# A change to a kernel

A Trainium2 kernel in Tile for eight cores. Each change is traced through the code before it is run; then its result is given, and at the end why.

## The inputs

From the reference program:

~~~python
D_MODEL = 1024
BATCH = 1
SEQ = 512
DEPTH = 2
N_MEM = 256
N_A_LAYERS = DEPTH // 2
N_B_LAYERS = DEPTH - N_A_LAYERS
QBLOCK = 128
TOK_HEADS = 12
HEAD_DIM = 64
MEM_HEADS = 4
MEM_HEAD_DIM = 64
TOK_WIDTH = TOK_HEADS * HEAD_DIM
MEM_WIDTH = MEM_HEADS * MEM_HEAD_DIM
MIX_WIDTH = TOK_WIDTH + MEM_WIDTH
MLA_Q_RANK = 256
MLA_KV_RANK = 128
MLA_NOPE = 64
MLA_ROPE = 32
MLA_V = HEAD_DIM
ROPE_THETA = 10000.0
MLA_IN = MLA_Q_RANK + MLA_KV_RANK + MLA_ROPE + MEM_WIDTH
NSA_GROUPS = 2
NSA_HPG = TOK_HEADS // NSA_GROUPS
NSA_BRANCHES = 3
CMP_LEN = 32
CMP_STRIDE = 16
CMP_HIDDEN = 256
SEL_LEN = 64
SEL_TOPK = 16
WINDOW = 512
NSA_IN = TOK_WIDTH + TOK_HEADS * NSA_BRANCHES + MEM_WIDTH
NSA_KV = NSA_BRANCHES * 2 * NSA_GROUPS * HEAD_DIM
D_FF = 2816
DN_ALPHA = (2 * DEPTH) ** 0.25
DN_BETA = (8 * DEPTH) ** -0.25
LN_EPS = 1e-5
RMS_EPS = 1e-6
NEG = -1e30
FORCE_BONUS = 1e4
kernel_name = "yoco_mla_nsa_macaron_deepnorm_mem"
_drawn_inputs = setup_float32
def setup_float32(seed: int = 0) -> dict:
    key = jax.random.key(0)
    ks = jax.random.split(key, 20)
    def nrm(k, shape, fan_in, gain=1.0):
        return jax.random.normal(k, shape, jnp.float32) * (gain * fan_in ** -0.5)
    def gain(k, shape):
        return 1.0 + 0.02 * jax.random.normal(k, shape, jnp.float32)
    return {
        "x": jax.random.normal(ks[0], (BATCH, SEQ, D_MODEL), jnp.float32),
        "mem": jax.random.normal(ks[1], (BATCH, N_MEM, D_MODEL), jnp.float32),
        "ln_g": gain(ks[2], (DEPTH, 3, D_MODEL)),
        "ln_b": 0.02 * jax.random.normal(ks[3], (DEPTH, 3, D_MODEL), jnp.float32),
        "ffn_w_gu": nrm(ks[4], (DEPTH, 2, D_MODEL, 2 * D_FF), D_MODEL),
        "ffn_w_down": nrm(ks[5], (DEPTH, 2, D_FF, D_MODEL), D_FF, DN_BETA),
        "w_mem_kv": nrm(ks[6], (DEPTH, D_MODEL, 2 * MEM_WIDTH), D_MODEL),
        "w_out": nrm(ks[7], (DEPTH, MIX_WIDTH, D_MODEL), MIX_WIDTH, DN_BETA),
        "mla_w_in": nrm(ks[8], (N_A_LAYERS, D_MODEL, MLA_IN), D_MODEL),
        "mla_q_norm_g": gain(ks[9], (N_A_LAYERS, MLA_Q_RANK)),
        "mla_kv_norm_g": gain(ks[10], (N_A_LAYERS, MLA_KV_RANK)),
        "mla_w_uq": nrm(ks[11], (N_A_LAYERS, MLA_Q_RANK, TOK_HEADS * (MLA_NOPE + MLA_ROPE)), MLA_Q_RANK),
        "mla_w_ukv": nrm(ks[12], (N_A_LAYERS, MLA_KV_RANK, TOK_HEADS * (MLA_NOPE + MLA_V)), MLA_KV_RANK),
        "nsa_w_in": nrm(ks[13], (N_B_LAYERS, D_MODEL, NSA_IN), D_MODEL),
        "nsa_w_kv": nrm(ks[14], (D_MODEL, NSA_KV), D_MODEL),
        "cmp_pos": 0.1 * jax.random.normal(ks[15], (2, CMP_LEN, HEAD_DIM), jnp.float32),
        "cmp_w1": nrm(ks[16], (2, CMP_LEN * HEAD_DIM, CMP_HIDDEN), CMP_LEN * HEAD_DIM),
        "cmp_b1": 0.02 * jax.random.normal(ks[17], (2, CMP_HIDDEN), jnp.float32),
        "cmp_w2": nrm(ks[18], (2, CMP_HIDDEN, HEAD_DIM), CMP_HIDDEN),
    }
def setup_float32(seed=0):
    import zlib
    import numpy as np
    out = dict(_drawn_inputs(seed))
    spreads = {}
    factors = {'mla_q_norm_g': 8.0,
     'mla_kv_norm_g': 8.0,
     'cmp_pos': 5.886,
     'cmp_b1': 28.247,
     'mem': 3.036,
     'w_mem_kv': 2.87}
    for name, (base, spread) in spreads.items():
        noise = np.random.default_rng([zlib.crc32(name.encode()), seed]).standard_normal(out[name].shape)
        drawn = base * np.exp(spread * noise) if base else spread * noise
        out[name] = __import__('jax').numpy.asarray(drawn.astype(out[name].dtype))
    for name, factor in factors.items():
        out[name] = (out[name] * factor).astype(out[name].dtype)
    return out
def setup_inputs():
    return {k: jnp.asarray(v).astype(jnp.bfloat16) for k, v in setup_float32(0).items()}
~~~

## The kernel

This version passes the check below. Parts that the changes do not touch are left out, as marked.

~~~python
import math
from contextlib import contextmanager
import ml_dtypes
import numpy as np
from concourse import bass, mybir
from concourse.libnrt import (
    PhysicalAddress,
    get_dma_mask_from_physical,
    logical_to_physical_core_id,
)
BF = mybir.dt.bfloat16
FH = mybir.dt.float16
F32 = mybir.dt.float32
I32 = mybir.dt.int32
ACT = mybir.ActivationFunctionType
OP = mybir.AluOpType
AX = mybir.AxisListType
BF_NP = ml_dtypes.bfloat16
ALPHA = 4.0 ** 0.25
LN_EPS = 1e-5 / (ALPHA * ALPHA)
RMS_EPS = 1e-6
NEG = -1e30
AHEAD = 3
PREWARM = 32
LEAD = 10.0
FUSE = ('down',)
def input_shard_spec():
    return {
        "mla_w_uq": (None, None, ("core_b", "hbm")),
        "mla_w_ukv": (None, None, ("core_b", "hbm")),
        "ffn_w_down": (None, None, ("core_b", "hbm"), None),
    }
def alibi_slopes(n):
    def pow2(k):
        start = 2.0 ** (-8.0 / k)
        return [start ** (i + 1) for i in range(k)]
    c = 2 ** math.floor(math.log2(n))
    s = pow2(c) + pow2(2 * c)[0::2][: n - c]
    return np.asarray(s, np.float32)
def consts():
    q = np.arange(128)
    key = np.arange(256)
# ... lines 43 to 84 left out
def route(arm, xor, avoid=0):
    base = arm.logical - arm.logical % 8
    rank = arm.logical % 8
    dst = logical_to_physical_core_id(base + (rank ^ xor), arm.node_id_4 & 1, trn_type="TRN2")
    mask = get_dma_mask_from_physical(arm.pa.phys, dst) & ~avoid
    pa = PhysicalAddress.from_phys(dst)
    return rank, pa.rid, pa.pnc, mask
def low(mask, n):
    found = [e for e in range(16) if mask >> e & 1][:n]
    assert len(found) == n
    return sum(1 << e for e in found)
LINK = {1: 0.85, 2: 1.25, 4: 1.45}
NBANKS = 7
FILLS = 4
FILL_LIFE = 4.0
TICK = 3.0
ENTRY = 3800
def _shape_of(shape, pattern, sizes):
    def parse(side):
        out, group = [], None
        for tok in side.replace("(", " ( ").replace(")", " ) ").split():
            if tok == "(":
                group = []
            elif tok == ")":
                out.append(group)
                group = None
            elif group is None:
                out.append([tok])
            else:
                group.append(tok)
        return out
    lhs, rhs = (parse(x) for x in pattern.split("->"))
    dims = dict(sizes)
    for group, size in zip(lhs, shape):
        unknown = [n for n in group if n not in dims]
        known = math.prod(dims[n] for n in group if n in dims)
        if unknown:
            dims[unknown[0]] = size // known
    return tuple(math.prod(dims[n] for n in group) for group in rhs)
class T:
    def __init__(self, shape, dt, make, key=None, gen=0, bufs=1, psum=False, group=None):
        self.shape, self.dt, self.make = tuple(shape), dt, make
        self.key, self.gen, self.bufs, self.psum, self.group = key, gen, bufs, psum, group
        self.dead = False
        self.real, self.users, self.writes, self.reads = None, [], [], []
    def get(self):
        if self.real is None:
            self.real = self.make()
        return self.real
    def __getitem__(self, idx):
        return V(self, (), self.shape, None)[idx]
class V:
    def __init__(self, base, chain, shape, box):
        self.base, self.chain, self.shape, self.box = base, chain, shape, box
    def __getitem__(self, idx):
        idx = idx if isinstance(idx, tuple) else (idx,)
        idx = idx + (slice(None),) * (len(self.shape) - len(idx))
        shape, box = [], []
        for i, n in zip(idx, self.shape):
            if isinstance(i, slice):
                lo, hi, step = i.indices(n)
                shape.append(max(0, -(-(hi - lo) // step)))
                box.append((lo, hi))
            else:
                box.append((i, i + 1))
        return V(self.base, self.chain + (("i", idx),), tuple(shape), self.box or tuple(box))
    def rearrange(self, pattern, **sizes):
        return V(self.base, self.chain + (("r", pattern, sizes),), _shape_of(self.shape, pattern, sizes), self.box)
    def bcast(self, axis, n):
        return V(self.base, self.chain + (("b", axis, n),), self.shape[:axis] + (n,) + self.shape[axis:], self.box)
    def resolve(self):
        x = self.base.get()
        for c in self.chain:
            if c[0] == "b":
                x = x.unsqueeze(c[1])
                x = x.broadcast_to([c[2] if i == c[1] else k for i, k in enumerate(x.shape)])
                continue
            x = x[c[1]] if c[0] == "i" else x.rearrange(c[1], **c[2])
        return x
def _meet(a, b):
    return all(x[0] < y[1] and y[0] < x[1] for x, y in zip(a, b))
def _real(x):
    return x.resolve() if isinstance(x, V) else x
class Op:
    def __init__(self, ways, outs, ins, lat):
        self.ways = ways
        self.eng = next(iter(ways)) if len(ways) == 1 else None
        self.dur = min(d for _, d in ways.values())
        self.outs, self.ins, self.lat = outs, ins, lat
        self.preds, self.succs, self.news, self.prio = {}, [], [], 0.0
        self.fill, self.until, self.fills = 0, None, []
        self.cols = int(self.dur / PE_COL)
class Recorder:
    GAP = {"PE": 0.17, "DVE": 0.15, "ACT": 0.17, "POOL": 0.2, "SP": 0.1}
    def __init__(self):
        self.ops, self.gens, self.lead, self.open = [], {}, 0.0, None
        self.filler = None
    def tile(self, pool, shape, dt, name, tag=None, bufs=None, psum=None, group=None, key=None):
        tag = tag or name
        kw = {} if bufs is None or psum is not None else {"bufs": bufs}
        make = lambda: pool.tile(shape, dt, tag=psum or tag, name=name, **kw)
        hist = self.gens.setdefault((id(pool), key or tag), [])
        t = T(shape, dt, make, (id(pool), key or tag), len(hist), bufs or 1, psum is not None, group)
        hist.append(t)
        return t
    def add(self, eng, emit, outs, ins, dur, lat=0.0):
        return self.add_any({eng: (emit, dur)}, outs, ins, lat)
    @contextmanager
    def fuse(self, kind):
        if kind not in FUSE:
            yield
            return
        self.open = []
        yield
        parts, self.open = self.open, None
        [eng] = {next(iter(p[0])) for p in parts}
        emits = [p[0][eng][0] for p in parts]
        def emit():
            for e in emits:
                e()
        def union(views):
            boxes = {}
            for v in views:
                box = boxes.get(v.base, v.box)
                boxes[v.base] = tuple((min(a, c), max(b, d)) for (a, b), (c, d) in zip(box, v.box))
            return [V(t, (), t.shape, box) for t, box in boxes.items()]
        self.add(eng, emit, union([v for p in parts for v in p[1]]), union([v for p in parts for v in p[2]]), sum(p[0][eng][1] for p in parts))
    def add_any(self, ways, outs, ins, lat=0.0):
        if self.open is not None:
            return self.open.append((ways, outs, ins))
        op = Op(ways, outs, ins, lat)
        eng = op.eng
        op.lead = self.lead
        for v, write in [(v, True) for v in outs] + [(v, False) for v in ins]:
            t = v.base
            if not t.users:
                op.news.append(t)
                hist = self.gens.get(t.key)
                if hist and t.gen >= t.bufs:
                    for u in hist[t.gen - t.bufs].users:
                        self._dep(op, u)
            for u, box, w in t.writes + (t.reads if write or t.psum else []):
                if u is op:
                    continue
                if not write and not w and eng and u.eng == eng:
                    continue
                if _meet(box, v.box) or (t.psum and (not eng or u.eng != eng or (w and write))):
                    self._dep(op, u)
            (t.writes if write else t.reads).append((op, v.box, write))
            if not t.users or t.users[-1] is not op:
                t.users.append(op)
        self.ops.append(op)
        if self.filler and eng != "PE" and not lat:
            for v in outs:
                n = math.prod(v.shape[1:])
                if not v.base.psum and v.base.dt in (FH, BF) and v.shape[0] == 128 and n >= 128:
                    self._spawn(v)
        return op
    def _spawn(self, v):
        n = math.prod(v.shape[1:])
        if n > 512:
            return
        for _ in range(FILLS):
            op = Op({"PE": (lambda: self.filler(v, n), n * PE_COL)}, [], [], 0.0)
            op.fill, op.lead = n, 0.0
            op.src = v.base
            on = self.ops[-1] if not self.ops[-1].fill else self.ops[-1].producer
            op.producer = on
            op.preds[on] = None
            on.fills.append(op)
            self.ops.append(op)
    def _dep(self, op, on):
        if on is not op and on not in op.preds:
            op.preds[on] = None
            on.succs.append(op)
    def _gap(self, a, b):
        if a.eng == b.eng and a.eng in ("PE", "POOL"):
            return a.lat
        return a.lat + self.GAP.get(a.eng, 0.17)
    def schedule(self):
        for op in reversed(self.ops):
            op.prio = op.dur + max((self._gap(op, s) + s.prio for s in op.succs), default=0.0)
        left = {op: len(op.preds) for op in self.ops}
        at = {op: 0.0 for op in self.ops}
        users_left = {}
        for op in self.ops:
            for v in {id(v.base): v.base for v in list(op.outs) + list(op.ins)}.values():
                if v.psum:
                    users_left[v] = users_left.get(v, 0) + 1
        engines = {e: [] for e in ("PE", "DVE", "ACT", "POOL", "SP")}
        free = dict.fromkeys(engines, 0.0)
        sp_next = 0
        sp_ops = [op for op in self.ops if op.eng == "SP"]
        for op in self.ops:
            if not left[op] and op.eng != "SP":
                for e in op.ways:
                    engines[e].append(op)
        banks = [0.0] * NBANKS
        held, order = {}, []
        sends_done = 0.0
        gate = {}
        done, recent, self.filled = 0, [], 0
        while done < len(self.ops):
            best = None
            for e, cand in engines.items():
                if e == "SP":
                    cand = [sp_ops[sp_next]] if sp_next < len(sp_ops) and not left[sp_ops[sp_next]] else []
                choice = None
                for op in cand:
                    t = max(at[op], free[e])
                    if op.fill:
                        if op.until is None:
                            op.until = at[op] + FILL_LIFE
                    need = sum(1 for n in op.news if n.psum)
                    if need:
                        if len(banks) < need:
                            continue
                        t = max(t, sorted(banks)[need - 1])
                    if e == "POOL" and op.lat:
                        t = max(t, sends_done)
                    if len(op.ways) > 1:
                        mine = t + op.ways[e][1]
                        if any(max(at[op], free[o]) + w[1] < mine for o, w in op.ways.items() if o != e):
                            continue
                    k = (t + (op.dur if op.fill else 0.0), -op.prio - op.lead + (1e6 - op.until if op.fill else 0.0))
                    if choice is None or k < choice[0]:
                        choice = (k, op, e)
                if choice and (best is None or choice[0] < best[0]):
                    best = choice
            if best is None:
                raise RuntimeError("no op can be placed")
            (t, _), op, op.eng = best
            op.emit, op.dur = op.ways[op.eng]
            if op.eng == "PE" and not op.fill and gate.get(op, -1.0) > free["PE"] - 0.12:
                op.dur += 0.11
            done += 1
            if op.fill:
                t -= op.dur
                while recent and recent[0][0] < t - TICK:
                    recent.pop(0)
                alive = t < op.until and not op.src.dead
                if alive and sum(n for _, n in recent) >= ENTRY:
                    at[op] = t + 0.15
                    done -= 1
                    continue
                if not alive:
                    engines["PE"].remove(op)
                    continue
                self.filled += 1
            if op.eng == "PE":
                recent.append((t, op.cols))
            for n in op.news:
                if n.psum:
                    banks.remove(min(banks))
            end = t + op.dur
            free[op.eng] = end
            if op.eng == "POOL" and op.lat:
                sends_done = end + op.lat
            if op.eng == "SP":
                sp_next += 1
            else:
                for e in op.ways:
                    engines[e].remove(op)
            order.append((t, len(order), op))
            for base in {id(v.base): v.base for v in list(op.outs) + list(op.ins)}.values():
                if base.psum:
                    users_left[base] -= 1
                    held[base] = max(held.get(base, 0.0), end)
                    if not users_left[base]:
                        banks.append(held[base] + 0.2)
            for n in op.news:
                if n.gen >= n.bufs:
                    self.gens[n.key][n.gen - n.bufs].dead = True
            for s in op.succs + op.fills:
                left[s] -= 1
                at[s] = max(at[s], end + self._gap(op, s))
                if op.eng != "PE":
                    gate[s] = max(gate.get(s, 0.0), end + self._gap(op, s))
                if not left[s] and s.eng != "SP":
                    for e in s.ways:
                        engines[e].append(s)
        self.span, self._order = max(t + op.dur for t, _, op in order), order
        return [op for _, _, op in order]
class Engine:
    def __init__(self, rec, name, real):
        self._rec, self._name, self._real = rec, name, real
    def __getattr__(self, method):
        def call(*args, **kw):
            outs = [args[0]] + [kw[k] for k in ("accum_out",) if k in kw]
            ins = [a for a in list(args[1:]) + [v for k, v in kw.items() if k != "accum_out"] if isinstance(a, V)]
            def emit():
                return getattr(self._real, method)(*[_real(a) for a in args], **{k: _real(v) for k, v in kw.items()})
            op = self._rec.add(self._name, emit, outs, ins, self._cost(method, outs[0], ins, args, len(outs) - 1))
            if op is not None:
                op.cols = math.prod(outs[0].shape[1:]) * ins[0].shape[0] // 128 if ins else 0
            return op
        return call
    def _cost(self, method, out, ins, args, accum=0):
        n = math.prod(out.shape[1:])
        if self._name == "PE":
            return max(0.055, n * PE_COL)
        if ins and method in ("tensor_reduce", "bn_stats"):
            n = math.prod(ins[0].shape[1:])
        if self._name == "ACT":
            return 0.055 + n * 0.00083 + 0.09 * len(ins[1:]) + 0.09 * accum
        if self._name == "POOL":
            return 0.3
        slow = any(v.base.psum or v.base.dt == F32 for v in ins[:1]) or method in ("scalar_tensor_tensor", "bn_stats", "reciprocal", "tensor_reduce")
        return 0.07 + n * (0.00104 if slow else 0.00052) + 0.05 * sum(1 for v in ins[1:] if math.prod(v.shape[1:]) == 1)
class Either:
    def __init__(self, rec, dve, act):
        self._rec, self._dve, self._act = rec, dve, act
    def _add(self, out, ins, dve_calls, act_calls):
        ways = {}
        for name, eng, calls in (("DVE", self._dve, dve_calls), ("ACT", self._act, act_calls)):
            def emit(eng=eng, calls=calls):
                for method, args, kw in calls:
                    getattr(eng._real, method)(*[_real(a) for a in args], **{k: _real(v) for k, v in kw.items()})
            dur = 0.0
            for method, args, kw in calls:
                vs = [a for a in list(args[1:]) + list(kw.values()) if isinstance(a, V)]
                dur += eng._cost(method, args[0], vs, args)
            ways[name] = (emit, dur)
        self._rec.add_any(ways, [out], ins)
    def copy(self, dst, src):
        self._add(dst, [src], [("tensor_copy", (dst, src), {})], [("copy", (dst, src), {})])
    def affine(self, whole, src, parts):
        dve = [("tensor_scalar", (o, i, a, b, OP.mult, OP.add), {}) for o, i, a, b in parts]
        act = [("activation", (o, i, ACT.Identity), dict(bias=b, scale=a)) for o, i, a, b in parts]
        self._add(whole, [src] + [x for p in parts for x in p[2:]], dve, act)
PE_COL = 0.00056
def kernel(tc, ins, outs):
    nc = tc.nc
    out = outs[0]
    SP = nc.sync
    rec = Recorder()
    PE, DVE, AC, PL = (
        Engine(rec, n, e) for n, e in (("PE", nc.tensor), ("DVE", nc.vector), ("ACT", nc.scalar), ("POOL", nc.gpsimd))
    )
    ANY = Either(rec, DVE, AC)
    GROUPS = [list(range(8))]
    C = {k: nc.inline_tensor(v, name="cst_" + k) for k, v in consts().items()}
# ... lines 427 to 431 left out
    with ExitStack() as st:
        wp = st.enter_context(tc.sbuf_pool(name="wp", bufs=1))
        fw = st.enter_context(tc.sbuf_pool(name="fw", bufs=2))
        ap_ = st.enter_context(tc.sbuf_pool(name="act", bufs=2))
# ... lines 436 to 439 left out
        warm = fs.tile([128, 512], F32, name="warm")
        still = wp.tile([128, 128], BF, name="still")
        nc.vector.memset(still[:], 0.5)
        def filler(v, n):
            to = warm[:, 0:n]
            if len(v.shape) == 3:
                to = to.rearrange("p (a b) -> p a b", b=v.shape[2])
            nc.tensor.matmul(to, still[:], v.resolve(), start=True, stop=True, skip_group_check=True)
        for _ in range(PREWARM):
            nc.tensor.matmul(warm[:, 0:128], still[:], still[:], start=True, stop=True, skip_group_check=True)
        rec.filler = filler
        def bank(shape, nm, dt=F32, key="m", bufs=2):
            return rec.tile(ps, shape, dt, nm, bufs=bufs, psum="b", key=key)
        def wt(shape, nm, dt=BF):
            return rec.tile(wp, shape, dt, nm)
        def load(eng, dst, src, ahead=None):
            size = math.prod(dst.shape) * (4 if dst.base.dt == F32 else 2)
            def emit():
                d = eng.dma_start(out=dst.resolve(), in_=src).ins
                if ahead is not None:
                    if len(ahead) >= AHEAD:
                        tc.add_manual_dep(
                            d, ahead[-AHEAD],
                            mybir.DependencyInfo(mybir.DependencyClass.Sync, mybir.DependencyReason.DATA),
                            reason="bounded run-ahead of the weight loads",
                        )
                    ahead.append(d.name)
            on_sp = eng is SP
            rec.add("SP" if on_sp else "ACT", emit, [dst], [], max(0.62, size / 330e3) if on_sp else 0.05, 2.0)
        ident2 = wt([128, 2, 128], "ident2")
        load(nc.scalar, ident2[:], C["ident"][:, :, :])
        ident = ident2[:, 0, :]
        identh = wt([128, 128], "identh", FH)
        DVE.tensor_copy(identh[:], ident)
        identq = ident2[:, 1, :]
        xin = []
        for s in range(2):
            t = rec.tile(ap_, [128, 1024], BF, f"xin{s}", tag=f"yy{s}", bufs=1)
            load(SP, t[:], ins["x"][0, bass.ds(h * 128 + s * 256, 128), :])
            xin.append(t)
        queue = []
        def bulk(dst, src):
            load(SP, dst, src, queue)
        def load_ffn(l, f, split):
            wgu = rec.tile(fw, [128, 8, 1408], BF, f"wgu{l}{f}", tag="wgu", bufs=2)
            wd = rec.tile(fw, [128, 6, 1024], BF, f"wd{l}{f}", tag="wd", bufs=2)
# ... lines 486 to 503 left out
        W = {}
# ... lines 505 to 512 left out
        early = rec.tile(wp, [128, 8192], BF, "early", tag="early")
        mem = early[:, 0:2048].rearrange("p (a b) -> p a b", a=2)
        memT = early[:, 2048:4096].rearrange("p (a b) -> p a b", a=8)
        wm = early[:, 4096:6144].rearrange("p (a b) -> p a b", a=8)
        w_in0 = wt([128, 8, 480], "w_in0")
        src = ins["mla_w_in"][0].rearrange("(k p) n -> p k n", p=128)
        bulk(w_in0[:, :, 0:416], src[:, :, 0:416])
        bulk(w_in0[:, :, 416:480], src[:, :, bass.ds(r * 64 + 416, 64)])
        uq = wt([128, 2, 3, 128], "uq")
        for k in range(2):
# ... lines 523 to 536 left out
        def load_wout(l):
            t = wt([128, 2, 1024], f"wout{l}")
            bulk(t[:, 0, :], ins["w_out"][l, bass.ds(r * 192, 128), :])
            bulk(t[0:64, 1, :], ins["w_out"][l, bass.ds(r * 192 + 128, 64), :])
            bulk(t[64:128, 1, :], ins["w_out"][l, bass.ds(r * 64 + 768, 64), :])
            return t
        wout = [load_wout(0)]
        W[0, 1] = load_ffn(0, 1, False)
        nkv = wt([128, 8, 6, 64], "nkv")
        src = ins["nsa_w_kv"].rearrange("(k p) (b g c) -> p k b g c", p=128, g=2, c=64)
        for i, b in enumerate((0, 1, 2, 4, 3, 5)):
            bulk(nkv[:, :, i, :], src[:, :, b, bass.ds(g, 1), :].rearrange("p k g c -> p k (g c)"))
        w2 = wt([128, 2, 2, 64], "w2")
        bulk(w2[:], ins["cmp_w2"].rearrange("j (c p) n -> p j c n", p=128))
        w_in1 = wt([128, 8, 265], "w_in1")
        src = ins["nsa_w_in"][0].rearrange("(k p) n -> p k n", p=128)
        bulk(w_in1[:, :, 0:192], src[:, :, bass.ds(r * 192, 192)])
        bulk(w_in1[:, :, 192:256], src[:, :, bass.ds(r * 64 + 804, 64)])
        bulk(w_in1[:, :, 256:265], src[:, :, bass.ds(r * 9 + 768, 9)])
        cmask = wt([128, 2, 48], "cmask")
        bulk(cmask[:], C["cmask"][bass.ds(pid, 1), :, :, :].rearrange("a s p n -> p (a s) n"))
        valid = wt([128, 2], "valid", F32)
        bulk(valid[:], C["valid"][bass.ds(pid, 1), :, :].rearrange("a p n -> (a p) n"))
        QT1 = [wt([68, 3, 128], f"QT1{s}", FH) for s in range(2)]
        KS = [[wt([68, 256], f"KS{b}{s}", FH) for s in range(2)] for b in range(2)]
        for s in range(2):
            bulk(QT1[s][64:68, :, :], C["aug"][bass.ds(pid, 1), :, :, :].rearrange("a p i n -> (a p) i n"))
            for b in range(2):
                bulk(KS[b][s][64:68, :], C["kaug"][:, s, :])
        KC = wt([68, 48], "KC", FH)
        bulk(KC[64:68, :], C["caug"][:, :])
        wout.append(load_wout(1))
        identf = identh[:]
        KT = [wt([128, 3, 256], f"KT{s}", FH) for s in range(2)]
        V0 = [wt([128, 2, 3, 64], f"V0{s}", FH) for s in range(2)]
        Z = wt([128, 2, 512], "Z", FH)
        Vc = wt([48, 64], "Vc", FH)
        KmT = wt([128, 256], "KmT", FH)
        Vm = wt([128, 2, 128], "Vm", FH)
        prm = wt([128, 96], "prm", F32)
        prm2 = wt([128, 39], "prm2", F32)
        posT = wt([128, 32], "posT")
        RX = [[[rec.tile(cm, [128, 1024], FH, f"rx{s}{st_}{p}") for p in range(2)] for st_ in range(2)] for s in range(2)]
        G0 = [rec.tile(cm, [128, 2, 128], FH, f"G0{s}") for s in range(2)]
        G1 = [rec.tile(cm, [128, 2, 3, 128], FH, f"G1{s}") for s in range(2)]
        OB = [rec.tile(cm, [128, 1024], BF, f"ob{s}") for s in range(2)]
        MANUAL = {mybir.EngineType.PE, mybir.EngineType.DVE, mybir.EngineType.Activation, mybir.EngineType.Pool, mybir.EngineType.SP}
        landing = [t.get()[:] for t in [t for a in RX for b in a for t in b] + G0 + G1 + OB]
        cc = st.enter_context(
            tc.collective(replica_groups=GROUPS, shared_outs=landing, sems=56, alternate_barrier_sems=True)
        )
        sems = iter(cc.sems)
        def act(shape, nm, s, dt=FH, tag=None, bufs=1):
            tag = tag or nm
            return rec.tile(ap_, shape, dt, f"{nm}{s}", tag=f"{tag}{s}", bufs=bufs)
        def small(shape, nm, s, dt=F32):
            return rec.tile(sm, shape, dt, f"{nm}{s}", tag=f"{nm}{s}", bufs=2)
        mhalf = wt([128, 2], "mhalf", F32)
        PL.memset(mhalf[:], -0.5)
        PL.memset(KC[0:64, :], 0.0)
        PL.memset(Vc[:], 0.0)
        def rsqrt(dst, v, eps, n, s):
            ve = small([128, n], f"ve{n}", s)
            PL.tensor_scalar(ve[:], v, eps, None, OP.add)
            PL.tensor_tensor(dst, ve[:], mhalf[:, 0:n], OP.pow)
        def send(xor, pairs, n=16):
            def emit():
# ... lines 604 to 615 left out
                for sem, (src, dst) in zip(ss, real):
                    cc.wait_inc(sem, n, acquire=[dst])
            size = sum(math.prod(src.shape) * 2 for src, _ in pairs)
            rec.add("POOL", emit, [d for _, d in pairs], [x for x, _ in pairs], 0.3, LINK[xor] + size / 131072 * 0.15 * 32 / n)
        def gather(src, dst):
# ... lines 621 to 637 left out
        H = [slice(0, 512), slice(512, 1024)]
        xT = [None, None]
        for s in range(2):
            xT[s] = act([128, 8, 128], "xT", s)
            for half in range(2):
                pt = bank([128, 4, 128], "pt", BF)
                for k in range(4):
                    PE.transpose(pt[:, k, :], xin[s][:, half * 512 + k * 128 : half * 512 + (k + 1) * 128], ident)
                ANY.copy(xT[s][:, half * 4 : half * 4 + 4, :], pt[:])
        pp = bank([128, 2, 128], "pp", BF)
        PE.transpose(pp[:, 0, 0:96], rows[0:96, 0, :], ident2[0:96, 0, 0:96])
        PE.transpose(pp[:, 1, 0:39], rows[0:39, 1, :], ident2[0:39, 0, 0:39])
# ... lines 650 to 652 left out
        COLS = [(0, i, i * 128) for i in range(4)] + [(1, i, 768 + i * 128) for i in range(4)]
        COLS += [(2, 0, 512), (2, 1, 640), (2, 2, 1280)]
        KORD = (0, 4, 1, 5, 2, 6, 3, 7)
        def gu_banks(s):
            return [bank([128, 4, 128], f"P0{s}", key=f"P0{s}", bufs=1), bank([128, 4, 128], f"P1{s}", key=f"P1{s}", bufs=1), bank([128, 3, 128], f"P2{s}", key=f"P2{s}", bufs=1)]
        def mid01(s, P, hT):
            t = act([128, 4, 128], "th", s)
            a = act([128, 4, 128], "ta", s, BF)
            u = act([128, 4, 128], "tu", s, BF)
            AC.activation(t[:], P[0][:], ACT.Tanh, scale=0.5)
            DVE.scalar_tensor_tensor(a[:], t[:], 1.0, P[0][:], OP.add, OP.mult)
            AC.activation(u[:], P[1][:], ACT.Copy, scale=0.25 / ALPHA)
            DVE.tensor_tensor(hT[:, 0:4, :], a[:], u[:], OP.mult)
        def mid2(s, P, hT):
            c = 0.25 / ALPHA
            t = act([128, 2, 128], "th2", s)
            a = act([128, 2, 128], "ta2", s, BF)
            AC.activation(t[:], P[2][:, 0:2, :], ACT.Tanh, scale=0.5)
            DVE.scalar_tensor_tensor(a[:], t[:], 1.0, P[2][:, 0:2, :], OP.add, OP.mult)
            DVE.scalar_tensor_tensor(hT[:, 4, :], a[:, 0, :], c, P[2][:, 2, :], OP.mult, OP.mult)
            DVE.scalar_tensor_tensor(hT[0:64, 5, :], a[0:64, 1, :], c, P[2][64:128, 1, :], OP.mult, OP.mult)
        def residual(acc, s, half):
            for k in range(4):
                PE.matmul(acc[:, k * 128 : (k + 1) * 128], xT[s][:, half * 4 + k, :], identq, start=False, stop=False, skip_group_check=True)
# ... lines 677 to 690 left out
        def ffn(s, l, f):
            wgu, wd = W[l, f]
            P = gu_banks(s)
# ... lines 694 to 709 left out
        def store(q, s, t):
            src = t[:]
            rec.add("SP", lambda: SP.dma_start(out=out[0, bass.ds(q * 128 + s * 256, 128), :], in_=src.resolve()), [], [src], 0.6)
        def reduce_ln(s, accs, idx, last=False):
# ... lines 714 to 745 left out
            D = act([128, 128], "Dl", s)
# ... lines 747 to 764 left out
        def attend(s, po, jobs):
            st_ = {}
            def scores(j):
                S = bank([128, 512], f"S{s}", key=f"S{s}")
                jobs[j][0](S)
                st_[j] = S
            def soft(j):
                _, n, coef, *_ = jobs[j]
                S = st_[j]
# ... lines 774 to 780 left out
                D = act([128, 128], "D", s, bufs=2)
                DVE.tensor_scalar(D[:], identf, ri[:], coef, OP.mult, OP.mult)
                st_[j] = (Pt, D)
            def turn(j):
                _, n, _, _, vb, _, _ = jobs[j]
                Pt, D = st_[j]
                pt = bank([128, 4, 128], f"PT{s}", key=f"PT{s}", bufs=1)
                kp = min(128, n)
                for b in range(len(vb)):
                    PE.matmul(pt[0:kp, b, :], Pt[:, b * 128 : b * 128 + kp], D[:], start=True, stop=True, skip_group_check=True)
                PT = act([128, 4, 128], "PT", s, bufs=2)
                ANY.copy(PT[0:kp, 0 : len(vb), :], pt[0:kp, 0 : len(vb), :])
                st_[j] = PT
            def values(j):
                _, n, _, dst, vb, start, stop = jobs[j]
                kp = min(128, n)
                for b, v in enumerate(vb):
                    PE.matmul(dst, v, st_[j][0:kp, b, :], start=start and b == 0, stop=stop and b == len(vb) - 1, skip_group_check=True)
# ... lines 799 to 810 left out
        def out_proj(s, l, po):
            oT = act([128, 2, 128], "oT", s)
            ANY.copy(oT[:], po[:])
            accs = [bank([128, 512], f"acc{s}{half}", key=f"acc{s}{half}", bufs=1) for half in range(2)]
            for half in range(2):
                for c in range(2):
                    PE.matmul(accs[half][:], oT[:, c, :], wout[l][:, c, H[half]], start=c == 0, stop=c == 1, skip_group_check=True)
                    if c == 0:
                        residual(accs[half], s, half)
            return accs
        def mem_kv():
# ... lines 822 to 833 left out
            for m in range(2):
                for k in range(8):
                    PE.matmul(pv[:, m, :], memT[:, k, m * 128 : (m + 1) * 128], wm[:, k, 128:256], start=k == 0, stop=k == 7, skip_group_check=True)
            ANY.copy(Vm[:], pv[:])
        def mla(s):
            pa = bank([128, 256], f"pa{s}", key=f"m{s}")
            pb = bank([128, 224], f"pb{s}", key=f"m{s}")
            for k in range(8):
                PE.matmul(pb[:], xT[s][:, k, :], w_in0[:, k, 256:480], start=k == 0, stop=k == 7)
            for k in range(8):
                PE.matmul(pa[:], xT[s][:, k, :], w_in0[:, k, 0:256], start=k == 0, stop=k == 7)
            ss = small([128, 2], "ss", s)
            rst = small([128, 2], "rst", s)
            junk = act([128, 256], "junk", s)
            R = act([128, 4, 128], "R", s)
            AC.activation(junk[:, 0:128], pb[:, 0:128], ACT.Square, scale=128.0 ** -0.5, accum_out=ss[:, 1:2])
            AC.activation(junk[:], pa[:], ACT.Square, scale=256.0 ** -0.5, accum_out=ss[:, 0:1])
            AC.copy(R[:, 0:2, :], pa[:].rearrange("p (a b) -> p a b", b=128))
            rsqrt(rst[:], ss[:], RMS_EPS, 2, s)
            DVE.tensor_copy(R[:, 2, :], pb[:, 0:128])
# ... lines 854 to 861 left out
            DD = act([128, 2, 128], "DD", s)
            for i in (1, 0):
                DVE.tensor_scalar(DD[:, i, :], identf, rst[:, i : i + 1], None, OP.mult)
            pl = bank([128, 2, 128], f"pl{s}", key=f"m{s}")
            PE.matmul(pl[:, 0, :], R[:, 2, :], DD[:, 1, :], start=True, stop=True, skip_group_check=True)
            PE.matmul(pl[:, 1, :], R[:, 3, :], identf, start=True, stop=True, skip_group_check=True)
            L = act([128, 2, 128], "L", s)
            DVE.tensor_scalar(L[:, 0, :], pl[:, 0, :], prm2[:, 38:39], None, OP.mult)
            DVE.tensor_copy(L[:, 1, :], pl[:, 1, :])
            send(4, [(L[:], G0[s][:])], 8)
            pc = bank([128, 2, 128], f"pc{s}", key=f"m{s}")
            for c in range(2):
                PE.matmul(pc[:, c, :], R[:, c, :], DD[:, 0, :], start=True, stop=True, skip_group_check=True)
            cqT = act([128, 2, 128], "cqT", s)
            for c in range(2):
                AC.activation(cqT[:, c, :], pc[:, c, :], ACT.Copy, scale=prm2[:, 36 + c : 37 + c])
            po = bank([128, 2, 128], f"po{s}", key=f"po{s}", bufs=1)
            pq = bank([128, 3, 128], f"pq{s}", key=f"m{s}")
            for i in range(3):
                for c in range(2):
# ... lines 882 to 885 left out
            def keys_values(side, src):
                cs = slice(side * 128, side * 128 + 128)
                pk = bank([64, 3, 128], f"pk{s}", key=f"m{s}")
                for i in range(3):
                    PE.matmul(pk[:, i, :], ukv[:, i, 0:64], src[:, 0, :], start=True, stop=True, skip_group_check=True)
                ANY.copy(KT[s][0:64, :, cs], pk[:])
                pv = bank([128, 3, 64], f"pv{s}", key=f"m{s}")
                PE.matmul(pv[:], src[:, 0, :], ukv[:, :, 64:128], start=True, stop=True, skip_group_check=True)
                ANY.copy(V0[s][:, side, :, :], pv[:])
                for i in range(3):
                    ANY.copy(KT[s][64:128, i, cs], src[64:128, 1, :])
            keys_values(0, L)
            keys_values(1, G0[s])
            n = 256 * (s + 1)
            def mem_scores(S):
                PE.matmul(S[:, 0:256], L[0:64, 1, :], KmT[0:64, :], start=True, stop=True)
            def tok_scores(i):
                def emit(S):
                    PE.matmul(S[:, n - 256 : n], ident, mask[:, 0, :], start=True, stop=False, skip_group_check=True)
                    for t in range(s + 1):
                        PE.matmul(S[:, t * 256 : t * 256 + 256], qT[:, i, :], KT[t][:, i, :], start=False, stop=True, skip_group_check=True)
                return emit
# ... lines 908 to 910 left out
            for i in range(3):
                jobs.append((tok_scores(i), n, inv, dsts[i], [V0[t][:, q, i, :] for t in range(s + 1) for q in range(2)], True, True))
            attend(s, po, jobs)
            return (out_proj(s, 0, po))
        def nsa_kv(s):
            pe1 = bank([128, 3, 128], f"pe{s}", key=f"m{s}")
            for i in range(2):
                for k in range(8):
                    PE.matmul(pe1[:, i, :], nkv[:, k, 2 * i : 2 * i + 2, :], xT[s][:, k, :], start=k == 0, stop=k == 7, skip_group_check=True)
            for k in range(8):
                PE.matmul(pe1[:, 2, :], xT[s][:, k, :], nkv[:, k, 4:6, :], start=k == 0, stop=k == 7, skip_group_check=True)
            E = act([128, 3, 128], "E", s)
            ANY.copy(E[:], pe1[:])
            gather(E[:], G1[s][:])
        def nsa_kv_spread(s):
            G = G1[s]
            for b in range(2):
                ANY.copy(KS[b][s][0:64, :].rearrange("p (q n) -> p q n", q=2), G[b * 64 : b * 64 + 64, :, 1, :])
            o = s * 256
            for j in range(2):
                pr_ = slice(j * 64, j * 64 + 64)
                ANY.copy(Z[0:64, j, o : o + 256].rearrange("p (q n) -> p q n", q=2), G[pr_, :, 0, :])
                for q in range(2):
                    b0 = o + q * 128
                    lo = 1 if b0 == 0 else 0
                    ANY.copy(Z[64:128, j, b0 + lo - 1 : b0 + 127], G[pr_, q, 0, lo:128])
        cz = []
        def compress(s):
            w0, nw, at = ((0, 15, 0), (15, 16, 32))[s]
            if not cz:
                cz.append(rec.tile(wp, [128, 2, 1024], FH, "cz", tag="w_in0"))
            zp = cz[0][:, s, 0:512].rearrange("p (j c w) -> p j c w", j=2, c=16)
            xr = cz[0][0:nw, s, 512:1024]
            for j in range(2):
                zw = Z[:, j, :].rearrange("p (w l e) -> p w l e", l=8, e=2)
                for hi in range(2):
                    o = j * 16 + hi * 8
                    DVE.tensor_tensor(
                        zp[:, j, hi * 8 : hi * 8 + 8, 0:nw].rearrange("p l w -> p w l"), zw[:, hi + w0 : hi + w0 + nw, :, 0],
                        posT[:, o : o + 8].bcast(1, nw), OP.add,
                    )
            pw = bank([nw, 512], f"pw{s}", key=f"pw{s}")
            for j in range(2):
                for c in range(16):
                    PE.matmul(pw[:, j * 256 : j * 256 + 256], zp[:, j, c, 0:nw], w1[:, j, c, :], start=c == 0, stop=c == 15, skip_group_check=True)
            ANY.copy(xr, pw[:])
            ph = bank([128, 4, nw], f"ph{s}", key=f"pw{s}")
            for i in range(4):
                PE.matmul(ph[:, i, :], xr[:, i * 128 : (i + 1) * 128], identf[0:nw, 0:nw], start=True, stop=True, skip_group_check=True)
            x = rec.tile(ap_, [128, 4, nw], F32, f"gx{s}", bufs=1)
            for i in range(4):
                DVE.tensor_scalar(x[:, i, :], ph[:, i, :], prm2[:, 32 + i : 33 + i], None, OP.add)
            x2 = rec.tile(ap_, [128, 4, nw], F32, f"gx2{s}", bufs=1)
            DVE.tensor_tensor(x2[:], x[:], x[:], OP.mult)
            DVE.tensor_scalar(x2[:], x2[:], 0.044715, 1.0, OP.mult, OP.add)
            DVE.tensor_tensor(x2[:], x2[:], x[:], OP.mult)
            AC.activation(x2[:], x2[:], ACT.Tanh, scale=math.sqrt(2.0 / math.pi))
            DVE.tensor_scalar(x2[:], x2[:], 0.5, 0.5, OP.mult, OP.add)
            gl = rec.tile(ap_, [128, 4, nw], FH, f"gl{s}", bufs=1)
            DVE.tensor_tensor(gl[:], x2[:], x[:], OP.mult)
            pc = bank([64, 2, 64], f"pcm{s}", key=f"pw{s}")
            for hc in range(2):
                PE.matmul(pc[0:64, 0, 0:nw], w2[:, 0, hc, :], gl[:, hc, :], start=hc == 0, stop=hc == 1, skip_group_check=True)
            for hc in range(2):
                PE.matmul(pc[at : at + nw, 1, :], gl[:, 2 + hc, :], w2[:, 1, hc, :], start=hc == 0, stop=hc == 1, skip_group_check=True)
            DVE.tensor_copy(KC[0:64, at : at + nw], pc[0:64, 0, 0:nw])
            DVE.tensor_copy(Vc[at : at + nw, :], pc[at : at + nw, 1, :])
        def nsa(s):
            pq = bank([128, 2, 128], f"pqn{s}", key=f"m{s}")
            for m in range(2):
                for k in KORD:
                    PE.matmul(pq[:, m, :], w_in1[:, k, m * 128 : (m + 1) * 128], xT[s][:, k, :], start=k == 0, stop=k == 7, skip_group_check=True)
            pg = bank([128, 9], f"pg{s}", key=f"m{s}")
            for k in range(8):
                PE.matmul(pg[:], xT[s][:, k, :], w_in1[:, k, 256:265], start=k == 0, stop=k == 7)
            q = QT1[s]
            qm = act([128, 128], "qm", s)
            DVE.tensor_scalar(qm[64:128, :], pq[64:128, 1, :], 0.125, None, OP.mult)
# ... lines 989 to 994 left out
            DVE.tensor_scalar(co[:, :, 0], co[:, :, 0], valid[:, s : s + 1], None, OP.mult)
            po = bank([128, 2, 128], f"pon{s}", key=f"po{s}", bufs=1)
            n = 256 * (s + 1)
            def mem_scores(S):
                PE.matmul(S[:, 0:256], qm[64:128, :], KmT[64:128, :], start=True, stop=True)
            def tok_scores(i, b):
                def emit(S):
                    PE.matmul(S[:, n - 256 : n], ident, mask[:, 1, :], start=True, stop=False, skip_group_check=True)
                    for t in range(s + 1):
                        PE.matmul(S[:, t * 256 : t * 256 + 256], q[:, i, :], KS[b][t][:], start=False, stop=True, skip_group_check=True)
                return emit
            nc_ = (15, 48)[s]
            def cmp_scores(i):
                def emit(S):
                    PE.matmul(S[:, 0:nc_], ident, cmask[:, s, 0:nc_], start=True, stop=False, skip_group_check=True)
                    PE.matmul(S[:, 0:nc_], q[:, i, :], KC[:, 0:nc_], start=False, stop=True, skip_group_check=True)
                return emit
            dsts = [po[0:64, 0, :], po[64:128, 0, :], po[0:64, 1, :]]
            jobs = [(mem_scores, 256, 1.0 / ALPHA, po[64:128, 1, :], [Vm[:, m, 64:128] for m in range(2)], True, True)]
            for i in range(3):
                for b in range(2):
                    vb = [G1[t][:, x, 2, b * 64 : b * 64 + 64] for t in range(s + 1) for x in range(2)]
                    jobs.append((tok_scores(i, b), n, co[:, i, b + 1 : b + 2], dsts[i], vb, i == b == 0, False))
            for i in range(3):
                jobs.append((cmp_scores(i), nc_, co[:, i, 0:1], dsts[i], [Vc[0:nc_, :]], False, True))
            attend(s, po, jobs)
            return (out_proj(s, 1, po))
        wgu, wd0 = W[0, 0]
        PP = [gu_banks(s) for s in range(2)]
        for k0 in range(0, 8, 2):
            for s in range(2):
                rec.lead = LEAD * (1 - s)
                for b, i, c in COLS:
                    for k in (k0, k0 + 1):
                        PE.matmul(PP[s][b][:, i, :], wgu[:, k, c : c + 128], xT[s][:, k, :], start=k == 0 and i == 0, stop=k == 7, skip_group_check=True)
        def lead(s):
            rec.lead = LEAD * (1 - s)
            return s
# ... lines 1033 to 1040 left out
        rec.lead = 0.0
# ... lines 1042 to 1045 left out
        w1 = rec.tile(wp, [128, 2, 16, 256], BF, "w1", tag="early")
        src = ins["cmp_w1"].rearrange("j (c p) n -> p j c n", p=128)
        for j in range(2):
            for c in range(0, 16, 4):
                bulk(w1[:, j, c : c + 4, :], src[:, j, c : c + 4, :])
        for s in range(2):
            reduce_ln(lead(s), mla(s), 1)
# ... lines 1053 to 1065 left out
        rec.lead = 0.0
# ... lines 1067 to 1075 left out
~~~

## The check

Each version is built for the chip and then run in the instruction-level simulator with its race detector on. The run must end, and the outputs must be finite and agree with the reference within bounds. A version can fail by a data race, a semaphore race, a deadlock, NaN or inf, wrong values, a read of memory that it has not written, or a refusal by the build. The simulator fills memory that was never written with NaN and refuses most reads of bytes that still belong to an earlier tile. Tile gives a tile its slot at its first write; tiles of one tag take their slots in the order in which the code first writes them, while other ready work may be reordered; a deadlock over slots is found when the kernel is built. The race detector takes semaphore waits and drains, with what follows from them, as order. Queue order serves between TensorE's matmuls and transposes, except in the row-tile case below; on another engine it does not order a compute instruction's write after an earlier compute instruction's read, whatever the distance. It also counts as data races, when nothing orders them, two engines on one PSUM bank and 32-partition quadrant, reads included; two matmuls from different row tiles of one tiling mode into one bank and quadrant; and two Pool instructions in which different Q7 cores both read or both write the same 16 partitions, the cores being counted from each operand's start partition. A wait on an engine's compute instruction covers its earlier compute instructions. Most reads of SBUF or PSUM bytes last written under another tensor's name are refused, padding included.

## Change 1, to the kernel above

~~~diff
--- before.py
+++ after.py
@@ -174,6 +174,7 @@
         self.preds, self.succs, self.news, self.prio = {}, [], [], 0.0
         self.fill, self.until, self.fills = 0, None, []
         self.cols = int(self.dur / PE_COL)
+        self.conf = (128, 128)
 class Recorder:
     GAP = {"PE": 0.17, "DVE": 0.15, "ACT": 0.17, "POOL": 0.2, "SP": 0.1}
     def __init__(self):
@@ -282,7 +283,7 @@
         banks = [0.0] * NBANKS
         held, order = {}, []
         sends_done = 0.0
-        gate = {}
+        gate, conf = {}, None
         done, recent, self.filled = 0, [], 0
         while done < len(self.ops):
             best = None
@@ -315,7 +316,7 @@
                 raise RuntimeError("no op can be placed")
             (t, _), op, op.eng = best
             op.emit, op.dur = op.ways[op.eng]
-            if op.eng == "PE" and not op.fill and gate.get(op, -1.0) > free["PE"] - 0.12:
+            if op.eng == "PE" and not op.fill and op.conf and (gate.get(op, -1.0) > free["PE"] - 0.12 or op.conf != conf):
                 op.dur += 0.11
             done += 1
             if op.fill:
@@ -332,6 +333,7 @@
                     continue
                 self.filled += 1
             if op.eng == "PE":
+                conf = op.conf or conf
                 recent.append((t, op.cols))
             for n in op.news:
                 if n.psum:
@@ -377,6 +379,8 @@
             op = self._rec.add(self._name, emit, outs, ins, self._cost(method, outs[0], ins, args, len(outs) - 1))
             if op is not None:
                 op.cols = math.prod(outs[0].shape[1:]) * ins[0].shape[0] // 128 if ins else 0
+            if op is not None and method == "matmul":
+                op.conf = (ins[0].shape[0], math.prod(ins[0].shape[1:]))
             return op
         return call
     def _cost(self, method, out, ins, args, accum=0):
@@ -557,13 +561,15 @@
         bulk(cmask[:], C["cmask"][bass.ds(pid, 1), :, :, :].rearrange("a s p n -> p (a s) n"))
         valid = wt([128, 2], "valid", F32)
         bulk(valid[:], C["valid"][bass.ds(pid, 1), :, :].rearrange("a p n -> (a p) n"))
-        QT1 = [wt([68, 3, 128], f"QT1{s}", FH) for s in range(2)]
-        KS = [[wt([68, 256], f"KS{b}{s}", FH) for s in range(2)] for b in range(2)]
+        QT1 = [wt([128, 3, 128], f"QT1{s}", FH) for s in range(2)]
+        KS = [[wt([128, 256], f"KS{b}{s}", FH) for s in range(2)] for b in range(2)]
+        KC = wt([128, 48], "KC", FH)
+        for t in QT1 + KS[0] + KS[1] + [KC]:
+            PL.memset(t[64:128], 0.0)
         for s in range(2):
             bulk(QT1[s][64:68, :, :], C["aug"][bass.ds(pid, 1), :, :, :].rearrange("a p i n -> (a p) i n"))
             for b in range(2):
                 bulk(KS[b][s][64:68, :], C["kaug"][:, s, :])
-        KC = wt([68, 48], "KC", FH)
         bulk(KC[64:68, :], C["caug"][:, :])
         wout.append(load_wout(1))
         identf = identh[:]
@@ -938,9 +944,10 @@
         def compress(s):
             w0, nw, at = ((0, 15, 0), (15, 16, 32))[s]
             if not cz:
-                cz.append(rec.tile(wp, [128, 2, 1024], FH, "cz", tag="w_in0"))
+                cz.append(rec.tile(wp, [128, 2, 1152], FH, "cz", tag="w_in0"))
             zp = cz[0][:, s, 0:512].rearrange("p (j c w) -> p j c w", j=2, c=16)
-            xr = cz[0][0:nw, s, 512:1024]
+            xr = cz[0][0:nw, s, 640:1152]
+            PL.memset(cz[0][:, s, 0:640], 0.0)
             for j in range(2):
                 zw = Z[:, j, :].rearrange("p (w l e) -> p w l e", l=8, e=2)
                 for hi in range(2):
@@ -949,11 +956,11 @@
                         zp[:, j, hi * 8 : hi * 8 + 8, 0:nw].rearrange("p l w -> p w l"), zw[:, hi + w0 : hi + w0 + nw, :, 0],
                         posT[:, o : o + 8].bcast(1, nw), OP.add,
                     )
-            pw = bank([nw, 512], f"pw{s}", key=f"pw{s}")
+            pw = bank([128, 512], f"pw{s}", key=f"pw{s}")
             for j in range(2):
                 for c in range(16):
-                    PE.matmul(pw[:, j * 256 : j * 256 + 256], zp[:, j, c, 0:nw], w1[:, j, c, :], start=c == 0, stop=c == 15, skip_group_check=True)
-            ANY.copy(xr, pw[:])
+                    PE.matmul(pw[:, j * 256 : j * 256 + 256], cz[0][:, s, (j * 16 + c) * 16 : (j * 16 + c) * 16 + 128], w1[:, j, c, :], start=c == 0, stop=c == 15, skip_group_check=True)
+            ANY.copy(xr, pw[0:nw, :])
             ph = bank([128, 4, nw], f"ph{s}", key=f"pw{s}")
             for i in range(4):
                 PE.matmul(ph[:, i, :], xr[:, i * 128 : (i + 1) * 128], identf[0:nw, 0:nw], start=True, stop=True, skip_group_check=True)
~~~

### Trace

1. The diff, hunk by hunk.
   - `Op.__init__`: new field `self.conf = (128, 128)`.
   - `schedule`: local `conf = None`. A PE op whose `op.conf` differs from the last one gets 0.11 more duration, and `conf = op.conf or conf` follows each PE op.
   - `Engine.call`: for `matmul`, `op.conf` is the stationary operand's (rows, columns).
   - `QT1`, `KS` and `KC` go from 68 to 128 partitions. `KC` is created earlier, and seven `PL.memset(t[64:128], 0.0)` are added before the DMAs into rows 64:68.
   - `cz` (tag `w_in0`) goes from 1024 to 1152 columns per `s`. `xr` moves to 640:1152, and a Pool memset clears 0:640.
   - `pw` becomes [128, 512], its stationary operand becomes 128 columns of `cz`, and the copy reads `pw[0:nw, :]`.

2. Can the `conf` code raise an error, or set it on nothing? `add` returns None inside `fuse`, because `self.open.append` returns None, and the new line tests `op is not None`. For a matmul `ins[0]` is the first V after the output, the stationary operand: `nkv[:, k, 2 * i : 2 * i + 2, :]` gives (128, 128), and `L[0:64, 1, :]` gives (64, 128). Fused ops and fillers keep the default. `op.dur` is reset from `op.ways` at each choice, so a filler that is retried accumulates nothing.

3. Can the altered durations break an order? They change which ready op is picked, on which engine an `ANY` op is placed, and which fillers are kept. `left[op]` still holds back every op with an unplaced predecessor. A PSUM tile takes an entry of `banks`, and gives it back only when `users_left` is zero, so at most 7 are live in any emitted order. SBUF reuse is an explicit dependency on `hist[t.gen - t.bufs].users`. The emitted order therefore stays topological, and Tile adds the semaphores.

4. Rows 64:128 of `QT1`, `KS`, `KC`: who writes, in which order? The memset covers partitions 64 to 127, box ((64,128), ...). The DMA writes `QT1[s][64:68, :, :]`, box ((64,68), ...). `_meet` is true, so the DMA op depends on the memset in the recorder, and Tile sees the same write-after-write pair. An SP op with `left` nonzero simply waits. The memsets have no predecessors, so no cycle arises there. Final rows 64:68 hold the constants, and rows 68:128 hold zero.

5. Are rows 0:64 complete for the wider read? `q[:, i, :]` and `KS[b][t][:]` used to read 68 rows, of which 0:64 are unchanged. `KS` is filled by `nsa_kv_spread`. `QT1`'s writer is in left-out lines, but the old read needed the same bytes. For `KC`, `PL.memset(KC[0:64, :], 0.0)` still comes later in the code and touches other partitions than `t[64:128]`; compression then writes columns 0:15 and 32:48. The read `KC[:, 0:nc_]` with `nc_` 15 or 48 finds all 128 rows written. The added 60 rows contribute 0 times 0, so the scores are unchanged.

6. Do the new Pool memsets race with another Pool instruction? A memset that starts at partition 64 and one that starts at 0 would be assigned cores differently, counted from the operand start. For `KC` the two memsets cover partitions 64:128 and 0:64, so no bytes are shared. The other six tiles have one printed Pool access each, and nothing printed on Pool reads them afterwards. No pair of Pool accesses to the same bytes is found.

7. Does a memset trigger filler matmuls? `_spawn` is called only for `v.shape[0] == 128`; the row memsets have 64. The `cz` memset has 128 rows and n = 640, and `if n > 512: return` ends it. No new PE read comes from this.

8. Is `cz` large enough, and is its slot free? It needs 2 × 1152 × 2 = 4608 bytes; `w_in0` has 8 × 480 × 2 = 7680 under the same tag. The first write is now the Pool memset for whichever `s` is compressed first. It is the `news` op of generation 1, so it depends on all users of `w_in0`, and Tile's release does the same. Other `cz` users could be placed before it only if they touched different boxes: the later `s` writes box (1,2) in dimension 1. Could `s` = 1 be emitted first, without waiting for generation 0? Its memset does not meet box (0,1), so the recorder gives it no edge to `w_in0`'s users.

9. That question needs closing. In code order `t.users` is empty only at the first compress, so only its first op carries the generation dependency. If the ops of `s` = 1 were emitted early, `cz` would be made while `w_in0` still had readers to come. The memset for `s` = 1 has no other recorded predecessor except the meeting boxes, so it has `left` = 0 at the start, and POOL is free then. Before the change the first `cz` op of `s` = 1 was the DVE add reading `Z`, which depended on `nsa_kv_spread(1)` and so on all of layer 0. The new memset reads nothing.

10. Follow it. At the start of `schedule`, `if not left[op] and op.eng != "SP"` puts the second compress's memset into POOL's candidates at time 0. Its `news` list is empty, so no bank or slot test holds it. Candidates are ranked by time first; POOL is idle apart from short memsets until the first sends, and this op can start at time 0. It is placed within the first few microseconds, long before the `w_in0` matmuls of `mla`, which follow the first FFN. Its emission calls `resolve`, then `T.get`, then `pool.tile(... tag="w_in0")` for `cz`.

11. What does Tile then see? Tag `w_in0` has one slot (`wp`, `bufs=1`). If `cz`'s memset is emitted before the `w_in0` loads, `cz` takes the slot first. The `w_in0` load then needs `cz` released, which needs `cz`'s last readers, the compress matmuls. Those need layer 0's results, hence `mla`, hence `w_in0`. If the `w_in0` load is emitted first, the memset waits for release of `w_in0` on Pool's queue, ahead of the `rsqrt` and `send` ops that `mla` and earlier stages need. Their results are needed before the last `w_in0` matmul. Either way there is a cycle.

12. Does anything restore the order? The recorder's only cross-generation edge is the `if not t.users` block, run once. `dead` concerns fillers only. Both compress calls are in left-out lines, but `cz` and Z's two `s` halves exist for two calls, and `KC` columns 32:48 need the second. The `pw` part is otherwise sound: the last slice is (31 × 16) = 496 to 624, below 640; rows at and above `nw` are finite and unread; [128, 512] F32 is 2048 bytes, one bank.

13. Weighing: values, space and shared bytes on Pool close. The second `cz` memset has no dependency at all in the recorder and is hoisted to the start, ahead of `w_in0`'s readers, which share its only slot. The forecast is a deadlock over that slot, found when the kernel is built.

Verdict before the run: it deadlocks (chance of passing: 7 in 100).

### Result

The version deadlocked.

~~~text
concourse.bass_interp.DeadlockException: Deadlock detected!
Tile w_in0_437 (needed by I-438, InstDMACopy from kernel.py::462) is waiting for a slot of tag 'w_in0' (without tag= or offset=, a tile's tag is its name) of pool 'wp' (bufs=1); all of that tag's slots are held by cz_193.
If the tiles on a line above must be live at the same time, raise bufs= for their tag or give some of them another tag.
Core 0, ins I-473, InstDMACopy from kernel.py::462 deadlocked waiting for instruction I-438, InstDMACopy from kernel.py::462 to start in instruction I-473
Core 0, ins I-475, InstDMACopy from kernel.py::462 deadlocked waiting for instruction I-473, InstDMACopy from kernel.py::462 to start in instruction I-475
Core 0, ins I-507, InstDMACopy from kernel.py::462 deadlocked waiting for instruction I-478, InstDMACopy from kernels/t
~~~

## Trying a fix

Step 11's first branch, through steps 9 and 10: `cz_193` holds tag `w_in0`'s only slot, so `w_in0_437`, needed by I-438, waits; the message is cut. Both memsets need the generation edge. One memset over both halves, at `cz`'s creation, supplies it and precedes both compressions.

~~~diff
--- before.py
+++ after.py
@@ -946,7 +946,7 @@
             if not cz:
                 cz.append(rec.tile(wp, [128, 2, 1152], FH, "cz", tag="w_in0"))
+                PL.memset(cz[0][:, :, 0:640], 0.0)
             zp = cz[0][:, s, 0:512].rearrange("p (j c w) -> p j c w", j=2, c=16)
             xr = cz[0][0:nw, s, 640:1152]
-            PL.memset(cz[0][:, s, 0:640], 0.0)
             for j in range(2):
                 zw = Z[:, j, :].rearrange("p (w l e) -> p w l e", l=8, e=2)
~~~

The single memset is `cz`'s first recorded op, so it follows every user of `w_in0`, and its box meets the additions of both halves. It covers 1280 columns, above `_spawn`'s limit of 512. Columns up to 624 stay initialised. The `w1` loads share the slip's shape but keep SP order. The remaining risk is a fault hidden by the failed build, such as one around the 128-row operands or the Pool memsets from partition 64. A pass is likely. Chance of passing: 86 in 100.

The patched version passed the check.

The run confirms the patch, though not on a chip: with one memset of both halves the version builds and passes. The patch cures the fault and keeps the 128-column operand of the `pw` matmuls and the 128-row tiles. It gives up clearing each half separately, so the first compression's additions wait for both halves to be cleared. The run tested the change's other hunks only together, so it proves none of them alone.

## Why change 1 failed

The deciding rule is in `add_any`: under `if not t.users:` only a tile's first recorded op gets edges to the earlier generation's users. The check's text adds that Tile gives the slot at the first write. Before the change the later call was protected by its first write to `cz`, a DVE addition that reads `Z` and so waits for layer 0's results.

On a chip. The build stops while the instructions are being ordered, so no program exists and nothing reaches a chip.

The trace in hindsight. The forecast was right, by the right cause. Steps 9 and 10 decided it.

Step 3's "SBUF reuse is an explicit dependency" holds for a tile's first recorded op only. Step 8's "The first write is now the Pool memset for whichever `s` is compressed first" holds in code order only. Its "Tile's release does the same" is false: the recorder's edge holds back the first memset, but Tile gives the slot to whichever tile is written first, as step 11 then says.

Step 11 left two branches open, and the message shows that the first occurred. The run does not test the second.

The order of the two `compress` calls rests on left-out lines, but either order leaves the later memset free. The patched version keeps the 128-row tiles and the wider `pw`, so the closures of steps 4 to 6 and of `pw` in step 12 fit its run.

To carry over. When an added write into a tile that reuses another tile's slot has no inputs, check that it is the tile's first recorded op or is ordered after that op, by overlapping accesses, by other dependencies or by the fixed order of the SP loads, since this recorder gives the slot dependency to the first op alone.
